# A change to a kernel

A Trainium2 kernel in raw Bass. Each change is traced through the code before it is run; then its result is given, and at the end why.

## The inputs

From the reference program:

~~~python
D_MODEL = 1024
BATCH = 1
SEQ = 1024
DEPTH = 1
D_CONV_A = D_MODEL
D_CONV_B = D_MODEL
K_SHORT = 3
K_CONF = 31
D_IN = 3 * D_CONV_A + 2 * D_CONV_B + 2 * D_MODEL
N_GROUPS = 4
EXPERTS_PER_GROUP = 8
N_EXPERTS = N_GROUPS * EXPERTS_PER_GROUP
TOP_K = 2
D_EXPERT = D_MODEL // 2
BLOCK_ROWS = 128
RMS_EPS = 1e-6
LN_EPS = 1e-5
kernel_name = "hybrid_shortconv_conformer_hmoe_block"
_drawn_inputs = setup_inputs
def setup_inputs(seed: int = 0) -> dict:
    key = jax.random.key(seed)
    ks = jax.random.split(key, 24)
    D, L = D_MODEL, DEPTH
    def nrm(k, shape, scale):
        return jax.random.normal(k, shape, jnp.float32) * scale
    return {
        "x": nrm(ks[0], (BATCH, SEQ, D), 1.0),
        "c": nrm(ks[1], (BATCH, D), 1.0),
        "w_ada": nrm(ks[2], (L, D, 6 * D), 0.5 * D ** -0.5),
        "b_ada": nrm(ks[3], (L, 6 * D), 0.02),
        "g_norm1": 1.0 + nrm(ks[4], (L, D), 0.05),
        "w_in": nrm(ks[5], (L, D, D_IN), D ** -0.5),
        "conv_a": nrm(ks[6], (L, K_SHORT, D_CONV_A), K_SHORT ** -0.5),
        "w_a_out": nrm(ks[7], (L, D_CONV_A, D), D_CONV_A ** -0.5),
        "conv_b": nrm(ks[8], (L, K_CONF, D_CONV_B), K_CONF ** -0.5),
        "b_conv_b": nrm(ks[9], (L, D_CONV_B), 0.02),
        "ln_conv_g": 1.0 + nrm(ks[10], (L, D_CONV_B), 0.05),
        "ln_conv_b": nrm(ks[11], (L, D_CONV_B), 0.02),
        "w_b_out": nrm(ks[12], (L, D_CONV_B, D), D_CONV_B ** -0.5),
        "w_o": nrm(ks[13], (L, D, D), D ** -0.5),
        "g_norm2": 1.0 + nrm(ks[14], (L, D), 0.05),
        "w_router_g": nrm(ks[15], (L, D, N_GROUPS), D ** -0.5),
        "b_router_g": nrm(ks[16], (L, N_GROUPS), 0.01),
        "w_router_e": nrm(ks[17], (L, D, N_EXPERTS), D ** -0.5),
        "b_router_e": nrm(ks[18], (L, N_EXPERTS), 0.01),
        "w_gate": nrm(ks[19], (L, N_EXPERTS, D, D_EXPERT), D ** -0.5),
        "w_up": nrm(ks[20], (L, N_EXPERTS, D, D_EXPERT), D ** -0.5),
        "w_down": nrm(ks[21], (L, N_EXPERTS, D_EXPERT, D), D_EXPERT ** -0.5),
        "g_final": 1.0 + nrm(ks[22], (D,), 0.05),
    }
def setup_inputs(seed=0):
    import zlib
    import numpy as np
    out = dict(_drawn_inputs(seed))
    spreads = {}
    factors = {'b_conv_b': 8.0,
     'ln_conv_g': 6.513,
     'ln_conv_b': 8.0,
     'g_norm2': 3.245,
     'b_router_g': 8.0,
     'b_router_e': 6.962}
    for name, (base, spread) in spreads.items():
        noise = np.random.default_rng([zlib.crc32(name.encode()), seed]).standard_normal(out[name].shape)
        drawn = base * np.exp(spread * noise) if base else spread * noise
        out[name] = __import__('jax').numpy.asarray(drawn.astype(out[name].dtype))
    for name, factor in factors.items():
        out[name] = (out[name] * factor).astype(out[name].dtype)
    return out
~~~

## The kernel

This version passes the check below. Parts that the changes do not touch are left out, as marked.

~~~python
from contextlib import ExitStack
import numpy as np
import concourse.bass as bass
from concourse import mybir
F32 = mybir.dt.float32
F32R = mybir.dt.float32r
I32 = mybir.dt.int32
ALU = mybir.AluOpType
ACT = mybir.ActivationFunctionType
AX_X = mybir.AxisListType.X
P = 128
RMS_EPS = 1e-6
# ... lines 13 to 31 left out
def slab_turn(n):
    j = n - 8 * NK
    slot = j % 3
    before = [8 * NK - 4, 8 * NK - 1, 8 * NK - 2][j] if j < 3 else n - 3
    return slot, 8 * W_PER_ROUND[slot] + j // 3, before
def encoder_block(nc, x, c, w_ada, b_ada, g_norm1, w_in, conv_a, w_a_out, conv_b, b_conv_b, ln_g, ln_b,
                  w_b_out, w_o, g_norm2, w_rg, b_rg, w_re, b_re, w_gate, w_up, w_down, g_final, out):
    S, D = x.shape
    KT = D // P
    NT = S // P
    H = S // 2
    KB, KA = conv_b.shape[0], conv_a.shape[0]
    PAD_B, PAD_A = KB // 2, KA // 2
    NG = w_rg.shape[1]
    NE = w_re.shape[1]
# ... lines 47 to 50 left out
    NBLK = PAIRS // P + NE
    NR = NG + NE
    assert D == S == 1024 and KT == 8 and NT == 8 and F == 512 and NBLK % 2 == 0
    with ExitStack() as ctx:
        base = (nc.sbuf_base + 63) // 64 * 64
        def at(name, offset, shape, dtype):
            return nc.alloc_sbuf_tensor_at(name, shape, dtype, offset=base + offset)
        T4 = 4 * D
        oA, oAl, oB, oBl = 0, 8 * T4, 16 * T4, 24 * T4
        oW = 32 * T4
# ... lines 61 to 84 left out
        w_raw = at("w_raw", oW, [P, 3, KT * P], F32)
        w_hi = at("w_hi", oW + 3 * T4, [P, 3, KT * P], F32R)
        w_lo = at("w_lo", oW + 6 * T4, [P, 3, KT * P], F32R)
        wo_buf = [at(f"wo_raw{i}", oW + o * T4, [P, D], F32) for i, o in enumerate((4, 7, 5, 8))]
        stream = at("stream", oS, [P, 4, D], F32)
        rows = at("rows", oR, [P, 4, D], F32)
        GT1, SH2, A2, GT2 = range(4)
        top = [oM]
        def small(name, shape, dtype=F32):
            n = int(np.prod(shape[1:])) * 4
            t = at(name, top[0], shape, dtype)
            top[0] += (n + 31) // 32 * 32
            return t
        glu_w = S + 2 * PAD_B
        glu = small("glu", [P, glu_w])
        s1 = at("s1", oM, [P, S], F32)
# ... lines 101 to 111 stand in the diff
        msq, root, newt = small("msq", [P, NT]), small("root", [P, NT]), small("newton", [P, NT])
        assert base + top[0] <= nc.sbuf_usable_end, (base + top[0], nc.sbuf_usable_end)
        junk3 = at("junk3", oW, [P, D], F32)
        h2 = at("h2", oW + T4, [P, 2, D], F32)
# ... lines 116 to 121 stand in the diff
        def rt(name, shape, dtype=F32):
            n = int(np.prod(shape[1:])) * 4
            t = at(name, ro[0], shape, dtype)
            ro[0] += (n + 31) // 32 * 32
            assert ro[0] <= oS + T4
# ... lines 127 to 160 left out
        idx_all = at("idx_all", oM + 1280, [P, NBLK + 2], I32)
# ... lines 162 to 174 left out
        xT_hi = at("xT_hi", oX, [P, 2, KT * P], F32R)
        xT_lo = at("xT_lo", oX + 2 * T4, [P, 2, KT * P], F32R)
        y_sb = at("y_sb", oX + 4 * T4, [P, 2, D], F32)
        xg = at("xg", oX + 6 * T4, [P, 2, D], F32)
        sg = at("sg", oX + 8 * T4, [P, F], F32)
        hid = at("hid", oX + 8 * T4 + 2048, [P, F], F32)
        y_last = at("y_last", 0, [P, D], F32)
        assert oX + 8 * T4 + 4096 <= oR
        f_x = [at("f_x0", 4 * 4 * C8, [P, 4, D], F32), at("f_x1", (NCH + 4) * 4 * C8, [P, 4, D], F32)]
        f_o = at("f_o", (2 * NCH + 4) * 4 * C8, [P, 4, D], F32)
        f_junk = at("f_junk", oX + 4 * T4, [P, D], F32)
        ps = ctx.enter_context(nc.psum_tensor("ps", [P, 4, S], F32))
        def dram(name, shape, dtype=F32):
            return nc.dram_tensor(name, shape, dtype, kind="Internal").ap()
        d_a = dram("d_short", [D, S])
        d_g = [dram("d_gate_a", [D, S]), dram("d_gate_b", [D, S])]
# ... lines 191 to 196 stand in the diff
        s_rows_in, s_g2_in, s_wr_in = sem("bias_rows_in"), sem("gfin_in"), sem("router_in")
        st_full = [sem(f"stream_full{i}") for i in range(4)]
# ... lines 199 to 209 left out
        s_conf, s_mean, s_cent, s_sq, s_var = sem("conf_ready"), sem("mean_ps"), sem("centred"), sem("squared"), sem("var_ps")
        s_ln, s_lsig, s_sw, s_bhi, s_blo = sem("ln_t"), sem("ln_sig"), sem("swish"), sem("conf_hi"), sem("conf_lo")
        ev2 = sem("evac_out")
        s_ma, sp_ma = sem("ma_ready"), sem("ma_spilled")
# ... lines 214 to 219 stand in the diff
                                                     sem("logits_ps"), sem("logits_sb"))
        s_exp, s_mask, s_rank, s_tab, s_pos = sem("exp_ready"), sem("mask_ready"), sem("rank_ps"), sem("tab_ready"), sem("pos_ready")
# ... lines 222 to 227 left out
        xg_full = [sem("xg_full0"), sem("xg_full1")]
        t_done, xThi, xTlo = sem("xT_done"), sem("xT_hi_done"), sem("xT_lo_done")
        sgd, hd, a_h = sem("sg_done"), sem("hid_done"), sem("hid_gated")
        ht_ps, ht_hi, ht_lo = sem("hT_ps"), sem("hT_hi_done"), sem("hT_lo_done")
        y_ev, y_st, h2_free, p_step, p_copy, moe_done = sem("y_evac"), sem("y_stored"), sem("h2_free"), sem("pool_step"), sem("pool_copy"), sem("moe_done")
# ... lines 233 to 250 left out
        M_WO = M_G2 + 1
        M_XR = M_WO + 1
        def tile(m):
            return stream[:, m % 4, :]
# ... lines 255 to 268 left out
        WO_SLAB = NK * KT + 2 * KT
# ... lines 270 to 273 left out
        def wait_wo(eng, k):
            if k < 3:
                slot, turn, _ = slab_turn(WO_SLAB + k)
                eng.wait_ge(wr_full[slot], 16 * (turn + 1))
# ... lines 278 to 282 left out
        def _(sp):
            def held(s, value):
                sp.wait_ge(s, value)
                sp.sem_inc(sp_step, 1)
# ... lines 287 to 294 left out
            sp.dma_start(rows[0:1, :, :], b_ada[2:6].unsqueeze(0)).then_inc(s_rows_in, 16)
            sp.wait_ge(s_cols, 2)
            with sp.Fori(0, KT) as ch:
                for kind in range(NK):
# ... lines 299 to 301 left out
                    if kind in (0, 2, 4, 5):
                        q = (0, 2, 4, 5).index(kind)
                        held(st_free[q], ch + M_ADA2 // 4)
                        sp.dma_start(stream[:, q, :], w_ada[bass.ds(ch * P, P), (2 + q) * D:(3 + q) * D]).then_inc(st_full[q], 16)
            def load_slab(n):
                slot, _, before = slab_turn(n)
                sp.wait_ge(w_lo_done, before + 1 + CREDIT_SLAB)
                sp.dma_start(raw3[:, slot], slab_out(n)).then_inc(wr_full[slot], 16)
# ... lines 310 to 314 left out
                load_tile(sp, M_A + k, d_a[k * P:(k + 1) * P, :])
            for j in range(KT):
# ... lines 317 to 322 stand in the diff
                sp.wait_ge(sp_ma, 16 * (j + 1))
                load_tile(sp, M_GB + 2 * j + 1, d_ma[j * P:(j + 1) * P, :])
                if j < KT - 3:
                    load_slab(n0 + KT + 3 + j)
                else:
                    k = j - (KT - 3)
                    slot, _, before = slab_turn(WO_SLAB + k)
                    sp.wait_ge(w_lo_done, before + 1 + CREDIT_SLAB)
                    sp.dma_start(wo_raw(k), w_o[k * P:(k + 1) * P, :]).then_inc(wr_full[slot], 16)
# ... lines 332 to 334 left out
            load_tile(sp, M_G2, g_norm2.partition_broadcast(P).rearrange("p a n -> p (a n)"))
            load_tile(sp, M_WO, w_o[(KT - 1) * P:KT * P, :])
            for i in range(NT):
                load_tile(sp, M_XR + i, x[i * P:(i + 1) * P, :])
                if i == 0:
                    sp.wait_ge(pe_slab, n0 + 2 * KT + CREDIT_SLAB)
                    sp.dma_start(w_r[:, :, 0:NG], w_rg.rearrange("(k p) n -> p k n", p=P)).then_inc(s_wr_in, 16)
                    sp.dma_start(w_r[:, :, NG:NR], w_re.rearrange("(k p) n -> p k n", p=P)).then_inc(s_wr_in, 16)
                    sp.dma_start(b_r[:, 0:NG], b_rg.partition_broadcast(P).rearrange("p a n -> p (a n)")).then_inc(s_wr_in, 16)
                    sp.dma_start(b_r[:, NG:NR], b_re.partition_broadcast(P).rearrange("p a n -> p (a n)")).then_inc(s_wr_in, 16)
            def load_gu(q, e):
                for part, w in ((0, w_gate), (1, w_up)):
                    dst = e_raw[:, q, part * D:(part + 1) * D].rearrange("p (k n) -> p k n", k=2)
                    src = w[bass.ds(e, 1), 2 * q * P:2 * (q + 1) * P, :].rearrange("a (p k) n -> p (a k) n", p=P)
                    sp.dma_start(dst, src).then_inc(e_full[q], 16)
# ... lines 350 to 365 left out
            with sp.Fori(0, NBLK) as b:
                with sp.If(b + 1 < n_blk):
# ... lines 368 to 372 left out
                    with sp.If(n_blk < b + 3):
                        for q in range(4):
                            sp.wait_ge(gu_lo, b * 4 + (4 + q + 1))
                            sp.sem_inc(e_full[q], 32)
# ... lines 377 to 381 left out
            for i in range(NT):
                sp.dma_start(f_x[i // 4][:, i % 4, :], d_x1[i * P:(i + 1) * P, :]).then_inc(x_full[i], 16)
                if i == 0:
                    sp.dma_start(rows[:, SH2, :], g_final.partition_broadcast(P).rearrange("p a n -> p (a n)")).then_inc(s_g2_in, 16)
# ... lines 386 to 391 left out
        def _(pool):
            g = nc.gpsimd
            steps = [0]
            def step(ins):
                steps[0] += 1
                ins.then_inc(s_fill, 1)
                pool.wait_ge(s_fill, steps[0])
            def held(s, value):
                pool.wait_ge(s, value)
                pool.sem_inc(p_step, 1)
# ... lines 402 to 406 left out
            g.memset(rows[:], 0.0).then_inc(s_const, 1)
            pool.wait_ge(s_const, 1)
            pool.wait_ge(s_a1, 1)
            for k in range(1, KT, 2):
                if k >= 3:
                    pool.wait_ge(s_hlo, k - 1)
                g.tensor_scalar(hsc[:, 1, :], xnT[:, k, :], a1[:, k:k + 1], modc[:, 0, k:k + 1], ALU.mult, ALU.add).then_inc(s_hp, 1)
# ... lines 414 to 417 left out
            def channel(ch):
                held(dve_evac, ch * 3 + (3 + CREDIT_DVE_EVAC))
                pool.dma_start(d_a[bass.ds(ch * P, P), :], conv_acc_a[:]).then_inc(sp_a, 16)
                for q in range(2):
                    held(act_evac, ch * 4 + (3 + q + CREDIT_ACT_EVAC))
                    pool.dma_start(d_g[q][bass.ds(ch * P, P), :], gate_st[:, q, :]).then_inc(sp_g[q], 16)
                for spilled, free in ((sp_a, a_free), (sp_g[0], g_free[0]), (sp_g[1], g_free[1])):
                    pool.wait_ge(spilled, ch * 16 + 16)
                    pool.sem_inc(free, 1)
            with pool.Fori(0, KT - 1) as ch:
# ... lines 428 to 430 left out
                g.tensor_tensor(running, running, conf[:, bass.ds(ch * S, S)], ALU.add).then_inc(s_csum, 1)
# ... lines 432 to 435 left out
            for j in range(KT):
# ... lines 437 to 439 left out
                pool.sem_inc(st_free[(M_GA + j) % 4], 1)
# ... lines 441 to 443 left out
            step(g.affine_select(out=tri[:], in_=ones[:], compare_op=ALU.is_gt, fill=0.0, base=0,
# ... lines 445 to 448 left out
            step(g.affine_select(out=tri_i[:], in_=ones[:], compare_op=ALU.is_ge, fill=0.0, base=0,
# ... lines 450 to 454 left out
            pool.sem_inc(s_const, 1)
            for i in range(NT):
                pool.wait_ge(s_x1, i + 1)
                pool.dma_start(d_x1[i * P:(i + 1) * P, :], tile(M_XR + i)).then_inc(sp_x1, 16)
# ... lines 459 to 464 stand in the diff
            step(g.memset(xg[:], 0.0))
            step(g.memset(idx_all[:, NBLK:], 2 * PAIRS))
            pool.wait_ge(s_pos, 1)
            def gather(slot, blk, n_copied):
                g.tensor_copy(g_idx[:, slot:slot + 1], idx_all[:, bass.ds(blk, 1)]).then_inc(p_copy, 1)
                held(p_copy, n_copied)
                g.indirect_dma_start(xg[:, slot, :], None, d_h2, bass.IndirectOffsetOnAxis(ap=g_idx[:, slot:slot + 1], axis=0),
                                     bounds_check=S - 1, oob_is_err=False).then_inc(xg_full[slot], 16)
            def scatter(rows_ap, idx_ap):
# ... lines 474 to 481 stand in the diff
            gather(1, 3, 4)
            g.tensor_copy(s_idx[:, 0:1], idx_all[:, 0:1]).then_inc(p_copy, 1)
            pool.wait_ge(p_copy, 5)
            pool.wait_ge(y_ev, 1 + CREDIT_Y)
            scatter(y_sb[:, 0, :], s_idx[:, 0:1])
            with pool.Fori(0, NBLK // 2 - 1) as pair:
                for s in range(2):
                    b = pair * 2 + (2 + s)
                    with pool.If(b < n_blk):
                        held(t_done, b + 1)
                        gather(s, b + 2, b * 2 + 2)
                        g.tensor_copy(s_idx[:, 1 - s:2 - s], idx_all[:, bass.ds(b - 1, 1)]).then_inc(p_copy, 1)
                        held(p_copy, b * 2 + 3)
                        pool.wait_ge(y_st, b * 16 - 16)
                        pool.sem_inc(y_free, 1)
                        held(y_ev, b + CREDIT_Y)
                        scatter(y_sb[:, 1 - s, :], s_idx[:, 1 - s:2 - s])
            g.tensor_copy(s_last[:], idx_all[:, bass.ds(n_blk - 1, 1)]).then_inc(p_copy, 1)
# ... lines 500 to 505 left out
            pool.sem_inc(moe_done, 1)
        @block.scalar
        def _(act):
# ... lines 509 to 514 left out
            for i in range(NT):
# ... lines 516 to 519 left out
                a.activation(xn[:, i, :], xn[:, i, :], ACT.Copy, scale=rstd[:, i:i + 1]).then_inc(s_xn, 1)
            act.sem_inc(act_evac, CREDIT_ACT_EVAC)
            for q in range(2):
                act.sem_inc(g_free[q], CREDIT_FREE)
            def split(n, slot, full, before):
                act.wait_ge(wr_full[slot], full)
                act.wait_ge(pe_slab, before)
                a.copy(w_hi[:, slot, :], w_raw[:, slot, :]).then_inc(w_hi_done, 1)
# ... lines 528 to 533 left out
            def channel(ch, last):
                for kind in range(NK):
# ... lines 536 to 542 left out
                    if name == "short_c":
                        act.wait_ge(dve_evac, ch * 3 + (2 - 3 + CREDIT_DVE_EVAC))
                        act.wait_ge(pe_slab, n_done)
                        a.copy(c_sb[:], src).then_inc(act_evac, 1)
                    if last and kind == NK - 1:
                        for k in range(KT):
# ... lines 549 to 553 left out
                            a.copy(A_hi[:, k, :], tile(M_A + k)).then_inc(s_ahi, 1)
# ... lines 555 to 567 left out
            def split2(n):
                if n < n0 + 2 * KT:
                    slot, turn, before = slab_turn(n)
# ... lines 571 to 580 left out
            def conf_hi(k):
                act.wait_ge(s_sw, k + 1)
                a.copy(B_hi[:, k, :], (s2 if k % 2 else ln_sw0)[:]).then_inc(s_bhi, 1)
            for j in range(KT):
                split2(n0 + j + 2)
                if j == 1:
                    for q in (GT1, SH2, A2, GT2):
                        act.wait_ge(s_bc, q + 1)
                        a.copy(rows[:, q, :], ps[:, 2 + q % 2, :]).then_inc(s_bcev, 1)
# ... lines 590 to 602 left out
            def wo_hi(k):
# ... lines 604 to 608 left out
                a.copy(B_hi[:, k, :], wo_raw(k)).then_inc(s_ohi, 1)
            for j in range(KT):
                if j == KT - 1:
                    for k in range(KT - 1):
                        wo_hi(k)
                act.wait_ge(s_m, j + 1)
# ... lines 615 to 632 stand in the diff
            a.activation(gsm[:, 5, :], gsm[:, 4, :], ACT.Exp).then_inc(s_exp, 1)
            a.activation(act_warm[:], ident[:, 0:1], ACT.Sigmoid).then_inc(s_warm, 1)
            def gu_split(q, full, before):
# ... lines 636 to 638 left out
                a.copy(e_hi[:, q, :], e_raw[:, q, :]).then_inc(gu_hi, 1)
            def d_split(q, full, before):
                act.wait_ge(e_full[4 + q], full)
# ... lines 642 to 650 stand in the diff
            def gate(par, value, before):
                act.wait_ge(gu_used, value)
# ... lines 653 to 655 left out
            for q in range(4):
                gu_split(q, 32, None)
# ... lines 658 to 664 stand in the diff
            gu_split(3, 64, 4)
            for q in range(2):
                d_split(q, 16, None)
            with act.Fori(0, NBLK // 2) as pair:
                for s in range(2):
                    b, par = pair * 2 + (1 + s), 1 - s
                    with act.If(b < n_blk):
                        x_hi(1 - par, b + 2)
# ... lines 673 to 686 left out
        def _(dve):
            v = nc.vector
            steps = [0]
            def step(ins):
                steps[0] += 1
                ins.then_inc(dv, 1)
                dve.wait_ge(dv, steps[0])
            def held(s, value):
                dve.wait_ge(s, value)
                dve.sem_inc(dve_held, 1)
# ... lines 697 to 701 left out
            dve.sem_inc(dve_evac, CREDIT_DVE_EVAC)
            dve.sem_inc(w_lo_done, CREDIT_SLAB)
            dve.sem_inc(a_free, CREDIT_FREE)
            dve.sem_inc(s_cols, 1)
            def split(slot, n_hi):
                dve.wait_ge(w_hi_done, n_hi)
                v.tensor_tensor(w_lo[:, slot, :], w_raw[:, slot, :], w_hi[:, slot, :].bitcast(F32), ALU.subtract).then_inc(w_lo_done, 1)
            def rms(stage, i):
                n = stage * NT + i + 1
                m, r, t = msq[:, i:i + 1], rstd[:, i:i + 1], newt[:, i:i + 1]
                v.tensor_scalar(m, ss[:, i:i + 1], 1.0 / D, RMS_EPS, ALU.mult, ALU.add).then_inc(s_msq, 1)
# ... lines 713 to 721 left out
            for i in range(NT):
# ... lines 723 to 726 left out
                for q in range(2):
# ... lines 728 to 735 left out
                    dve.sem_inc(st_free[m % 4], 1)
            dve.sem_inc(s_macc, 1)
# ... lines 738 to 744 left out
            dve.sem_inc(s_a1, 1)
# ... lines 746 to 750 left out
            def h_even(k):
                if k >= 2:
                    dve.wait_ge(s_hlo, k - 1)
                v.tensor_scalar(hsc[:, 0, :], xnT[:, k, :], a1[:, k:k + 1], modc[:, 0, k:k + 1], ALU.mult, ALU.add).then_inc(s_h, 1)
            h_even(0)
            for k in range(KT):
# ... lines 757 to 761 left out
                v.tensor_tensor(A_lo[:, k, :], hsc[:, k % 2, :], A_hi[:, k, :].bitcast(F32), ALU.subtract).then_inc(s_hlo, 1)
# ... lines 763 to 768 left out
            def channel(ch, last):
# ... lines 770 to 774 left out
                for kind in range(NK):
# ... lines 776 to 803 left out
                    if kind in (0, 2, 4, 6):
# ... lines 805 to 808 left out
                        dve.sem_inc(st_free[q], 1)
                    if last and kind == NK - 1:
                        for k in range(KT):
                            dve.wait_ge(s_ahi, k + 1)
                            v.tensor_tensor(A_lo[:, k, :], tile(M_A + k), A_hi[:, k, :].bitcast(F32), ALU.subtract).then_inc(s_alo, 1)
                            dve.wait_ge(s_alo, k + 1)
                            dve.sem_inc(st_free[(M_A + k) % 4], 1)
                        split(W_SLOT[k2], ch * NK + (kind + 3))
                    for t in (LAST_TAPS if last else TAPS).get(kind, []):
# ... lines 818 to 822 left out
                        else:
                            if last:
                                dve.wait_ge(s_csum, KT + 1)
                            v.scalar_tensor_tensor(conf[:, bass.ds(ch * S, S)], glu[:, t:t + S], w, conv_acc_b[:],
                                                   ALU.mult, ALU.add).then_inc(s_conf, 1)
# ... lines 828 to 849 left out
            def conf_lo(k):
                dve.wait_ge(s_bhi, k + 1)
                v.tensor_tensor(B_lo[:, k, :], (s2 if k % 2 else ln_sw0)[:], B_hi[:, k, :].bitcast(F32), ALU.subtract).then_inc(s_blo, 1)
            def add_squares(k, other, ready, n):
# ... lines 854 to 856 left out
                v.tensor_tensor(conf_sq[:, k, :], conf_sq[:, k, :], conf_sq[:, other, :], ALU.add).then_inc(s_sqs, 1)
            for j in range(KT):
# ... lines 859 to 862 left out
                if j == 1:
                    dve.wait_ge(s_mean, 1)
                    for k in range(KT):
                        u = conf[:, k * S:(k + 1) * S]
                        v.scalar_tensor_tensor(u, ps[:, 2, :], -1.0, u, ALU.mult, ALU.add).then_inc(s_cent, 1)
# ... lines 868 to 875 left out
                if j == 3:
                    dve.wait_ge(s_cent, KT)
                    dve.wait_ge(s_var, 1)
                    v.tensor_scalar(ps[:, 3, :], ps[:, 3, :], LN_EPS, None, ALU.add).then_inc(s_lnv, 1)
# ... lines 880 to 883 left out
                    step(v.scalar_tensor_tensor(s2[:], s2[:], -0.5, ps[:, 3, :], ALU.mult, ALU.mult))
                    step(v.scalar_tensor_tensor(ps[:, 3, :], s2[:], 1.5, s1[:], ALU.add, ALU.mult))
# ... lines 886 to 891 left out
            def wo_lo(k):
                dve.wait_ge(s_ohi, k + 1)
                v.tensor_tensor(B_lo[:, k, :], wo_raw(k), B_hi[:, k, :].bitcast(F32), ALU.subtract).then_inc(s_olo, 1)
                dve.wait_ge(s_olo, k + 1)
            for j in range(KT):
                if j == KT - 1:
                    for k in range(KT - 1):
# ... lines 899 to 904 stand in the diff
                dve.wait_ge(pe_slab, n0 + KT + j + 1 + CREDIT_SLAB)
                wait_tile(dve, mg)
# ... lines 907 to 912 stand in the diff
                else:
                    dve.wait_ge(s_blo, KT)
                v.tensor_tensor(s2[:], s1[:], tile(mm), ALU.add).then_inc(s_m, 1)
                dve.wait_ge(s_m, j + 1)
                dve.sem_inc(st_free[mm % 4], 1)
                dve.wait_ge(s_mhi, j + 1)
                v.tensor_tensor(A_lo[:, j, :], s2[:], A_hi[:, j, :].bitcast(F32), ALU.subtract).then_inc(s_mlo, 1)
                split2(n0 + KT + j + 2)
            wo_lo(KT - 1)
# ... lines 922 to 929 stand in the diff
                step(v.tensor_tensor(s1[:], ps[:, i % 2, :], rows[:, GT1, :], ALU.mult))
# ... lines 931 to 947 stand in the diff
            def bc(ap, shape):
                return ap.to_broadcast(shape)
# ... lines 950 to 952 left out
            def one_hot(dst, values, best, iota, width, tmp):
                shape = [P, NT, width]
                step(v.tensor_tensor(tmp, values, bc(best.unsqueeze(2), shape), ALU.is_equal))
                step(v.scalar_tensor_tensor(tmp, tmp, -FAR, iota, ALU.mult, ALU.add))
                step(v.tensor_reduce(row(2), tmp, AX_X, ALU.min))
                step(v.tensor_tensor(dst, tmp, bc(row(2).unsqueeze(2), shape), ALU.is_equal))
            lg, lexp = logits[:, :, 0:NG], logits[:, :, NG:NR]
            step(v.tensor_reduce(row(0), lg, AX_X, ALU.max))
            step(v.tensor_tensor(tg[:], lg, bc(row(0).unsqueeze(2), [P, NT, NG]), ALU.subtract))
            dve.sem_inc(s_e, 1)
# ... lines 963 to 975 left out
            dve.sem_inc(s_e, 1)
# ... lines 977 to 982 left out
            dve.sem_inc(s_mask, 1)
# ... lines 984 to 993 left out
            dve.sem_inc(s_nb, 1)
# ... lines 995 to 1006 left out
            for k in range(2):
# ... lines 1008 to 1013 left out
                if k == 0:
# ... lines 1015 to 1018 left out
                    dve.sem_inc(s_cmp, 1)
            dve.wait_ge(s_tabp, 1)
            step(v.tensor_copy(tab[:, NBLK:NBLK + 1], ps[0:1, 1, H + NBLK:H + NBLK + 1]))
            step(v.tensor_scalar(tab[:, NBLK + 1:NBLK + 2], ps[0:1, 1, H + NBLK:H + NBLK + 1], -1.0, None, ALU.add))
            v.tensor_scalar(tab[:, 0:NBLK], ps[0:1, 1, H:H + NBLK], float(NE - 1), None, ALU.min).then_inc(s_tab, 1)
            dve.wait_ge(s_inv, 1)
            step(v.tensor_scalar(no_row[:], ps[:, 2, 0:NBLK], 0.0, 2.0 * PAIRS, ALU.is_equal, ALU.mult))
            step(v.scalar_tensor_tensor(idx_all[:, 0:NBLK], ps[:, 2, 0:NBLK], -1.0, no_row[:], ALU.add, ALU.add))
            v.tensor_copy(w_all[:], ps[:, 2, NBLK:2 * NBLK]).then_inc(s_pos, 1)
            for s, n in ((hd, CREDIT_HID), (y_ev, CREDIT_Y), (y_free, CREDIT_STORE)):
                dve.sem_inc(s, n)
            def gu_split(q, value):
                dve.wait_ge(gu_hi, value)
                v.tensor_tensor(e_lo[:, q, :], e_raw[:, q, :], e_hi[:, q, :].bitcast(F32), ALU.subtract).then_inc(gu_lo, 1)
# ... lines 1033 to 1041 stand in the diff
                dve.wait_ge(a_h, n)
                v.tensor_tensor(hid[:], ps[:, par, F:2 * F], hid[:], ALU.mult).then_inc(hd, 1)
            def h_lo(value):
                dve.wait_ge(ht_hi, value)
                v.tensor_tensor(hT_lo[:].rearrange("p f n -> p (f n)"), ps[:, 3, 0:F],
                                hT_hi[:].rearrange("p f n -> p (f n)").bitcast(F32), ALU.subtract).then_inc(ht_lo, 1)
            def y_out(dst, blk, used):
                dve.wait_ge(d_used, used)
                v.scalar_tensor_tensor(dst, ps[:, 3, :], w_all[:, bass.ds(blk, 1)], rows[:, GT2, :], ALU.mult, ALU.mult).then_inc(y_ev, 1)
            n_blk = dve.value_load(tab[0:1, NBLK:NBLK + 1], min_val=PAIRS // P, max_val=NBLK - 1)
            for q in range(2):
                gu_split(q, q + 1)
# ... lines 1054 to 1060 stand in the diff
            gu_split(3, 8)
            for q in range(2):
                d_split(q, q + 1)
            with dve.Fori(0, NBLK // 2) as pair:
                for s in range(2):
                    b, par = pair * 2 + (1 + s), 1 - s
                    with dve.If(b < n_blk):
                        x_lo(1 - par, b + 2)
# ... lines 1069 to 1089 left out
        def _(pe):
# ... lines 1091 to 1095 left out
            pe.sem_inc(pe_slab, CREDIT_SLAB)
# ... lines 1097 to 1152 left out
            def mean():
                pe.wait_ge(act_evac, CREDIT_ACT_EVAC + 4 * KT)
                for q in (GT1, SH2, A2, GT2):
                    if q >= 2:
                        pe.wait_ge(s_bcev, q - 1)
                    rows_sum(q, 2 + q % 2)
                pe.wait_ge(s_bcev, 3)
# ... lines 1160 to 1162 left out
            def variance():
                pe.wait_ge(s_sqs, 6)
                pe.wait_ge(s_bcev, 4)
                statistic(ps[:, 3, :], [conf_sq[:, 0, :], conf_sq[:, 4, :]], s_var)
            pe.wait_ge(dve_evac, CREDIT_DVE_EVAC + 3 * KT)
            for j in range(KT):
                slot, _, _ = slab_turn(n0 + j)
# ... lines 1170 to 1174 left out
                slab_product(slot, ps[:, j % 2, :], s_alo if j == 0 else None, None, (5, variance) if j == 3 else None).then_inc(pe_slab, 1)
                if j == 1:
                    mean()
            for j in range(KT):
                slot, _, _ = slab_turn(n0 + KT + j)
# ... lines 1180 to 1182 left out
                else:
                    pe.wait_ge(ev2, j - 1)
                for k in range(KT):
                    if j == 0:
                        pe.wait_ge(s_blo, k + 1)
                    for h in range(2):
                        ch_ = slice(h * H, (h + 1) * H)
                        last = three(ps[:, j % 2, ch_], w_hi[:, slot, k * P:(k + 1) * P], w_lo[:, slot, k * P:(k + 1) * P],
                                     B_hi[:, k, ch_], B_lo[:, k, ch_], k == 0, k == KT - 1)
# ... lines 1192 to 1211 stand in the diff
                for k in range(KT):
                    if i == 0:
                        pe.wait_ge(s_olo, k + 1)
                        pe.wait_ge(s_mlo, k + 1)
                    for h in range(2):
                        ch_ = slice(h * H, (h + 1) * H)
                        last = three(ps[:, i % 2, ch_], A_hi[:, k, i * P:(i + 1) * P], A_lo[:, k, i * P:(i + 1) * P],
                                     B_hi[:, k, ch_], B_lo[:, k, ch_], k == 0, k == KT - 1)
                last.then_inc(pe_o, 1)
# ... lines 1221 to 1229 stand in the diff
            t.matmul(ps[:, 0, 0:NT * NE], tri[:], mask[:].rearrange("p i e -> p (i e)"), start=True, stop=False)
            t.matmul(ps[:, 0, 0:NT * NE], ones[:], cum[:, 0:NT, :].rearrange("p i e -> p (i e)"), start=False, stop=True)
            t.matmul(ps[0:NE, 1, 0:1], cum[:, NT, :], ones[:, 0:1], start=True, stop=True).then_inc(s_rank, 1)
            pe.wait_ge(s_nb, 1)
            t.matmul(ps[:, 3, 0:NE], nb_b[:], tri[0:NE, 0:NE], start=True, stop=True).then_inc(s_start, 1)
            t.matmul(ps[0:NE, 3, H:H + 1], tri_i[0:NE, 0:NE], nb_e[:], start=True, stop=True).then_inc(s_pend, 1)
# ... lines 1236 to 1241 left out
            inverse(0)
            pe.wait_ge(s_cmp, 1)
# ... lines 1244 to 1254 stand in the diff
                    last = t.transpose(ps[:, 3, f * P:(f + 1) * P], hid[:, f * P:(f + 1) * P], ident[:])
                last.then_inc(ht_ps, 1)
            def gate_up(q, par, b):
                pe.wait_ge(gu_lo, b * 4 + (q + 1))
                for kk in range(2):
                    k = 2 * q + kk
                    for part in range(2):
                        mv = slice(part * D + kk * F, part * D + (kk + 1) * F)
                        last = three(ps[:, par, part * F:(part + 1) * F], xT_hi[:, par, k * P:(k + 1) * P], xT_lo[:, par, k * P:(k + 1) * P],
                                     e_hi[:, q, mv], e_lo[:, q, mv], k == 0, k == KT - 1)
                last.then_inc(gu_used, 1)
            def down(q, value):
                pe.wait_ge(d_lo, value)
                for kk in range(2):
                    f = 2 * q + kk
                    for h in range(2):
                        ch_ = slice(kk * D + h * H, kk * D + (h + 1) * H)
                        last = three(ps[:, 3, h * H:(h + 1) * H], hT_hi[:, f, :], hT_lo[:, f, :],
                                     e_hi[:, 4 + q, ch_], e_lo[:, 4 + q, ch_], f == 0, f == FT - 1)
                last.then_inc(d_used, 1)
            n_blk = pe.value_load(tab[0:1, NBLK:NBLK + 1], min_val=PAIRS // P, max_val=NBLK - 1)
# ... lines 1276 to 1283 stand in the diff
                for s in range(2):
                    b, par = pair * 2 + (1 + s), 1 - s
                    with pe.If(b < n_blk):
                        pe.wait_ge(xg_full[1 - par], pair * 16 + 32)
                        pe.wait_ge(xTlo, b + 1)
                        rows_transpose(1 - par)
# ... lines 1290 to 1308 left out
def kernel(**inputs):
# ... lines 1310 to 1323 left out
    S, D = arrays["in_x_dram"].shape
# ... lines 1325 to 1328 left out
~~~

## The check

Each version is built for the chip and then run in the instruction-level simulator with its race detector on. The run must end, and the outputs must be finite and agree with the reference within bounds. A version can fail by a data race, a semaphore race, a deadlock, NaN or inf, wrong values, a read of memory that it has not written, or a refusal by the build. The simulator fills memory that was never written with NaN and refuses most reads of bytes that still belong to an earlier tile.

## Change 1, to the kernel above

~~~diff
--- before.py
+++ after.py
@@ -101,11 +101,14 @@
         s2 = small("s2", [P, S])
         ident = small("ident", [P, P])
         ones = small("ones", [P, P])
+        mrow = at("mrow", top[0], [3 * KT, P], F32)
         mean_w = small("mean_w", [P, P])
         cols = small("cols", [P, KT, N_ROWS])
         colc = small("colc", [P, N_ROWS])
+        mod2c = at("mod2c", top[0], [P, 3, KT], F32)
         modc = small("modc", [P, 2, KT])
         a1 = small("a1", [P, KT])
+        a2c = at("a2c", top[0], [P, KT], F32)
         sig_c = small("sig_c", [P, KT])
         ss = small("ss", [P, NT])
         rstd = small("rstd", [P, NT])
@@ -116,6 +119,10 @@
         w_r = at("w_r", oW + 3 * T4, [P, KT, NR], F32)
         b_r = at("b_r", oW + 3 * T4 + 2048, [P, NR], F32)
         logits = at("logits", oW + 3 * T4 + 4096, [P, NT, NR], F32)
+        w_r2 = at("w_r2", oW + 3 * T4 + 2240, [P, KT, NR], F32)
+        w_sh = at("w_sh", oW + 3 * T4 + 5248, [P, KT, NR], F32)
+        cst = at("cst", oW + 3 * T4 + 6400, [P, NR], F32)
+        x1T_last = at("x1T_last", oB, [P, S], F32)
         tri = at("tri", oW + 3 * T4 + 8192, [P, P], F32)
         onesr = ones
         ro = [oW + 3 * T4 + 8192 + 512]
@@ -191,6 +198,7 @@
         d_ma = dram("d_ma", [D, S])
         d_x1 = dram("d_x1", [S, D])
         d_h2 = dram("d_h2", [S, D])
+        d_mod2 = dram("d_mod2", [2, D])
         def sem(name):
             return ctx.enter_context(nc.semaphore(name))
         s_par, s_const, s_fill = sem("params_in"), sem("const_ready"), sem("const_steps")
@@ -214,6 +222,8 @@
         s_m, s_mhi, s_mlo = sem("m_f32"), sem("m_hi"), sem("m_lo")
         s_bc, s_bcev = sem("rows_ps"), sem("rows_act")
         s_ohi, s_olo = sem("wo_hi"), sem("wo_lo")
+        s_mod2, s_modT, s_modTev, s_wr2, s_cst, s_cstev = (sem("mod2_rows"), sem("mod2T_ps"), sem("mod2T_sb"), sem("w_r2_ready"),
+                                                           sem("cst_ps"), sem("cst_sb"))
         s_bk, wo_full = sem("last_out_slab_k"), [sem(f"wo_full{i}") for i in range(4)]
         pe_o, s_x1, s_ss3, s_h2 = sem("pe_o"), sem("x1_ready"), sem("ssq3"), sem("h2_ready")
         sp_x1, sp_h2, s_h2T, s_h2Tc, s_lg, s_lgev = (sem("x1_spilled"), sem("h2_spilled"), sem("h2T_ps"), sem("h2T_sb"),
@@ -317,6 +327,14 @@
                 sp.wait_ge(sp_g[0], 16 * (j + 1))
                 load_tile(sp, M_GA + j, d_g[0][j * P:(j + 1) * P, :])
                 load_slab(n0 + 3 + j)
+                if j == KT - 2:
+                    sp.wait_ge(s_bcev, 3)
+                    sp.wait_ge(s_var, 1)
+                    sp.dma_start(d_mod2.unsqueeze(0), rows[0:1, SH2:A2 + 1, :]).then_inc(s_mod2, 16)
+                    sp.dma_start(mrow[2 * KT:3 * KT, :], g_norm2.rearrange("a (k p) -> (a k) p", p=P)).then_inc(s_mod2, 16)
+                if j == KT - 1:
+                    sp.wait_ge(s_mod2, 32)
+                    sp.dma_start(mrow[0:2 * KT, :], d_mod2.rearrange("q (k p) -> (q k) p", p=P)).then_inc(s_mod2, 16)
             for j in range(KT):
                 sp.wait_ge(sp_g[1], 16 * (j + 1))
                 load_tile(sp, M_GB + 2 * j, d_g[1][j * P:(j + 1) * P, :])
@@ -459,6 +477,8 @@
                 pool.wait_ge(s_h2, i + 1)
                 pool.dma_start(d_h2[i * P:(i + 1) * P, :], h2[:, i % 2, :]).then_inc(sp_h2, 16)
                 pool.wait_ge(sp_x1, 16 * (i + 1))
+                if i < NT - 4:
+                    pool.wait_ge(s_h2T, i + 1)
                 pool.sem_inc(st_free[(M_XR + i) % 4], 1)
                 pool.wait_ge(sp_h2, 16 * (i + 1))
                 pool.sem_inc(h2_free, 1)
@@ -474,8 +494,10 @@
                 g.indirect_dma_start(d_x1, bass.IndirectOffsetOnAxis(ap=idx_ap, axis=0), rows_ap, None,
                                      bounds_check=S - 1, oob_is_err=False, compute_op=ALU.add).then_inc(y_st, 16)
             n_blk = pool.value_load(tab[0:1, NBLK:NBLK + 1], min_val=PAIRS // P, max_val=NBLK - 1)
-            gather(0, 0, 1)
-            gather(1, 1, 2)
+            for slot in range(2):
+                g.indirect_dma_start(xg[:, slot, :], None, d_h2, bass.IndirectOffsetOnAxis(ap=idx_all[:, slot:slot + 1], axis=0),
+                                     bounds_check=S - 1, oob_is_err=False).then_inc(xg_full[slot], 16)
+                pool.sem_inc(p_copy, 1)
             pool.wait_ge(t_done, 1)
             gather(0, 2, 3)
             pool.wait_ge(t_done, 2)
@@ -615,18 +637,21 @@
                 a.copy(A_hi[:, j, :], s2[:]).then_inc(s_mhi, 1)
                 split2(n0 + KT + j + 2)
             wo_hi(KT - 1)
-            def h2_copy(i):
+            def x1T_copy(i):
                 act.wait_ge(s_h2T, i + 1)
-                if i >= 1:
-                    act.wait_ge(s_lg, i)
-                a.copy(s2[:], ps[:, 2, :]).then_inc(s_h2Tc, 1)
+                if i == NT - 1:
+                    a.copy(x1T_last[:], ps[:, 0, :]).then_inc(s_h2Tc, 1)
+                else:
+                    if i >= 1:
+                        act.wait_ge(s_lg, i)
+                    a.copy(s2[:], ps[:, 2, :]).then_inc(s_h2Tc, 1)
             for i in range(NT):
                 act.wait_ge(s_x1, i + 1)
                 a.activation(junk3[:], tile(M_XR + i), ACT.Square, accum_out=ss[:, i:i + 1]).then_inc(s_ss3, 1)
                 take_root(1, i)
                 if i >= 1:
-                    h2_copy(i - 1)
-            h2_copy(NT - 1)
+                    x1T_copy(i - 1)
+            x1T_copy(NT - 1)
             act.wait_ge(s_e, 1)
             a.activation(tg[:], tg[:], ACT.Exp).then_inc(s_exp, 1)
             act.wait_ge(s_e, 2)
@@ -642,9 +667,9 @@
                 if before is not None:
                     act.wait_ge(d_used, before)
                 a.copy(e_hi[:, 4 + q, :], e_raw[:, 4 + q, :]).then_inc(d_hi, 1)
-            def x_hi(slot, value):
+            def x_hi(slot, value, bank=2):
                 act.wait_ge(t_done, value)
-                a.copy(xT_hi[:, slot, :], ps[:, 2, :]).then_inc(xThi, 1)
+                a.copy(xT_hi[:, slot, :], ps[:, bank, :]).then_inc(xThi, 1)
             def h_hi(value):
                 act.wait_ge(ht_ps, value)
                 a.copy(hT_hi[:].rearrange("p f n -> p (f n)"), ps[:, 3, 0:F]).then_inc(ht_hi, 1)
@@ -658,7 +683,7 @@
             act.wait_ge(s_tab, 1)
             n_blk = act.value_load(tab[0:1, NBLK:NBLK + 1], min_val=PAIRS // P, max_val=NBLK - 1)
             x_hi(0, 1)
-            x_hi(1, 2)
+            x_hi(1, 2, 1)
             for q in range(3):
                 gu_split(q, 64, q + 1)
             gate(0, 4, None)
@@ -899,6 +924,7 @@
                         wo_lo(k)
                     wait_tile(dve, M_G2)
                     dve.wait_ge(s_bcev, 4)
+                    dve.wait_ge(s_mod2, 32)
                     step(v.scalar_tensor_tensor(rows[:, A2, :], rows[:, A2, :], 1.0, tile(M_G2), ALU.add, ALU.mult))
                     dve.sem_inc(st_free[M_G2 % 4], 1)
                 mg, mm = M_GB + 2 * j, M_GB + 2 * j + 1
@@ -907,6 +933,10 @@
                 step(v.tensor_tensor(s1[:], ps[:, j % 2, :], tile(mg), ALU.mult))
                 dve.sem_inc(ev2, 1)
                 dve.sem_inc(st_free[mg % 4], 1)
+                if j == 2:
+                    dve.wait_ge(s_modT, 1)
+                    step(v.tensor_copy(mod2c[:].rearrange("p q k -> p (q k)"), ps[:, 2, 0:3 * KT]))
+                    dve.sem_inc(s_modTev, 1)
                 wait_tile(dve, mm)
                 if j >= 1:
                     dve.wait_ge(s_mlo, j)
@@ -922,8 +952,13 @@
             dve.sem_inc(st_free[M_WO % 4], 1)
             def logits_evac(i):
                 dve.wait_ge(s_lg, i + 1)
+                raw = ps[:, 3, 0:NR] if i < NT - 1 else ps[:, 3, H:H + NR]
+                v.scalar_tensor_tensor(logits[:, i, :], raw, rstd[:, i:i + 1], cst[:], ALU.mult, ALU.add).then_inc(s_lgev, 1)
+            def router_weights():
                 dve.wait_ge(s_wr_in, 64)
-                v.tensor_tensor(logits[:, i, :], ps[:, 3, 0:NR], b_r[:], ALU.add).then_inc(s_lgev, 1)
+                step(v.scalar_tensor_tensor(a2c[:], mod2c[:, 1, :], 1.0, mod2c[:, 2, :], ALU.add, ALU.mult))
+                v.tensor_tensor(w_r2[:], w_r[:], a2c[:].unsqueeze(2).to_broadcast([P, KT, NR]), ALU.mult).then_inc(s_wr2, 1)
+                v.tensor_tensor(w_sh[:], w_r[:], mod2c[:, 0, :].unsqueeze(2).to_broadcast([P, KT, NR]), ALU.mult).then_inc(s_wr2, 1)
             for i in range(NT):
                 xt = tile(M_XR + i)
                 dve.wait_ge(pe_o, i + 1)
@@ -931,17 +966,23 @@
                 dve.sem_inc(ev2, 1)
                 wait_tile(dve, M_XR + i)
                 v.tensor_tensor(xt, s1[:], xt, ALU.add).then_inc(s_x1, 1)
+                if i == 2:
+                    dve.wait_ge(s_cst, 1)
+                    step(v.tensor_tensor(cst[:], ps[:, 3, H:H + NR], b_r[:], ALU.add))
+                    dve.sem_inc(s_cstev, 1)
                 if i >= 2:
                     logits_evac(i - 2)
                 dve.wait_ge(s_ss3, i + 1)
                 step(rms(1, i))
+                if i == NT - 1:
+                    logits_evac(NT - 2)
                 if i >= 2:
                     dve.wait_ge(h2_free, i - 1)
-                    dve.wait_ge(s_h2T, i - 1)
                 hh = h2[:, i % 2, :]
                 step(v.scalar_tensor_tensor(hh, xt, rstd[:, i:i + 1], rows[:, A2, :], ALU.mult, ALU.mult))
                 v.tensor_tensor(hh, hh, rows[:, SH2, :], ALU.add).then_inc(s_h2, 1)
-            logits_evac(NT - 2)
+                if i == 0:
+                    router_weights()
             logits_evac(NT - 1)
             dve.wait_ge(s_lgev, NT)
             dve.wait_ge(s_const, 2)
@@ -1033,9 +1074,9 @@
             def d_split(q, value):
                 dve.wait_ge(d_hi, value)
                 v.tensor_tensor(e_lo[:, 4 + q, :], e_raw[:, 4 + q, :], e_hi[:, 4 + q, :].bitcast(F32), ALU.subtract).then_inc(d_lo, 1)
-            def x_lo(slot, value):
+            def x_lo(slot, value, bank=2):
                 dve.wait_ge(xThi, value)
-                v.tensor_tensor(xT_lo[:, slot, :], ps[:, 2, :], xT_hi[:, slot, :].bitcast(F32), ALU.subtract).then_inc(xTlo, 1)
+                v.tensor_tensor(xT_lo[:, slot, :], ps[:, bank, :], xT_hi[:, slot, :].bitcast(F32), ALU.subtract).then_inc(xTlo, 1)
             def hidden(par, n):
                 dve.wait_ge(sgd, n)
                 v.tensor_tensor(hid[:], ps[:, par, 0:F], sg[:], ALU.mult).then_inc(a_h, 1)
@@ -1054,7 +1095,7 @@
             x_lo(0, 1)
             for q in range(2, 4):
                 gu_split(q, q + 1)
-            x_lo(1, 2)
+            x_lo(1, 2, 1)
             for q in range(3):
                 gu_split(q, 4 + q + 1)
             hidden(0, 1)
@@ -1192,20 +1233,36 @@
                     if j == KT - 1 and k < KT - 1:
                         last.then_inc(s_bk, 1)
                 last.then_inc(pe_slab, 1)
-            def h2_transpose(i):
-                pe.wait_ge(s_h2, i + 1)
-                if i >= 1:
+                if j == 1:
+                    pe.wait_ge(s_mod2, 48)
+                    t.transpose(ps[:, 2, 0:3 * KT], mrow[:], ident[0:3 * KT, 0:3 * KT]).then_inc(s_modT, 1)
+            def x1_transpose(i):
+                pe.wait_ge(s_x1, i + 1)
+                if i == NT - 1:
+                    pe.wait_ge(ev2, KT + NT - 1)
+                elif i >= 1:
                     pe.wait_ge(s_h2Tc, i)
+                else:
+                    pe.wait_ge(s_modTev, 1)
+                dst = ps[:, 0 if i == NT - 1 else 2, :]
                 for k in range(KT):
-                    last = t.transpose(ps[:, 2, k * P:(k + 1) * P], h2[:, i % 2, k * P:(k + 1) * P], ident[:])
+                    last = t.transpose(dst[:, k * P:(k + 1) * P], tile(M_XR + i)[:, k * P:(k + 1) * P], ident[:])
                 last.then_inc(s_h2T, 1)
             def router(i):
+                if i == 0:
+                    pe.wait_ge(s_wr2, 2)
+                    for k in range(KT):
+                        last = t.matmul(ps[:, 3, H:H + NR], ones[:], w_sh[:, k, :], start=(k == 0), stop=(k == KT - 1))
+                    last.then_inc(s_cst, 1)
                 pe.wait_ge(s_h2Tc, i + 1)
-                pe.wait_ge(s_wr_in, 64)
-                if i >= 1:
+                x1T = s2 if i < NT - 1 else x1T_last
+                dst = ps[:, 3, 0:NR] if i < NT - 1 else ps[:, 3, H:H + NR]
+                if i == NT - 1:
+                    pe.wait_ge(s_cstev, 1)
+                elif i >= 1:
                     pe.wait_ge(s_lgev, i)
                 for k in range(KT):
-                    last = t.matmul(ps[:, 3, 0:NR], s2[:, k * P:(k + 1) * P], w_r[:, k, :], start=(k == 0), stop=(k == KT - 1))
+                    last = t.matmul(dst, x1T[:, k * P:(k + 1) * P], w_r2[:, k, :], start=(k == 0), stop=(k == KT - 1))
                 last.then_inc(s_lg, 1)
             for i in range(NT):
                 pe.wait_ge(ev2, KT - 1 + i)
@@ -1221,9 +1278,9 @@
                 if i >= 2:
                     router(i - 2)
                 if i >= 1:
-                    h2_transpose(i - 1)
+                    x1_transpose(i - 1)
+            x1_transpose(NT - 1)
             router(NT - 2)
-            h2_transpose(NT - 1)
             router(NT - 1)
             pe.wait_ge(s_mask, 1)
             pe.wait_ge(ev2, KT + NT)
@@ -1244,11 +1301,11 @@
             t.matmul(ps[0:1, 1, H:H + NBLK + 1], ones[0:NE, 0:1], cmp_b[:], start=True, stop=True).then_inc(s_tabp, 1)
             inverse(1).then_inc(s_inv, 1)
             pe.wait_ge(s_pos, 1)
-            def rows_transpose(slot):
+            def rows_transpose(slot, bank=2):
                 for k in range(KT):
                     pair_k = xg[:, slot, k // 2 * 2 * P:(k // 2 + 1) * 2 * P].rearrange("t (p w) -> t w p", w=2)
                     cols_k = pair_k[:, k % 2, :]
-                    last = t.transpose(ps[:, 2, k * P:(k + 1) * P], cols_k, ident[:])
+                    last = t.transpose(ps[:, bank, k * P:(k + 1) * P], cols_k, ident[:])
                 last.then_inc(t_done, 1)
             def hidden_transpose():
                 for f in range(FT):
@@ -1276,8 +1333,8 @@
             pe.wait_ge(xg_full[0], 16)
             rows_transpose(0)
             pe.wait_ge(xg_full[1], 16)
+            rows_transpose(1, 1)
             pe.wait_ge(xTlo, 1)
-            rows_transpose(1)
             for q in range(4):
                 gate_up(q, 0, 0)
             with pe.Fori(0, NBLK // 2) as pair:
~~~

### Trace

1. Hunks in order.
 - Allocation: `mrow` (24 partitions x 512 B) over `mean_w`; `mod2c` (96 B) over `modc` and `a1`; `a2c` (32 B) over `sig_c`.
 - Router area: `w_r2`, `w_sh`, `cst` added; `x1T_last` at `oB`.
 - DRAM `d_mod2`; six semaphores.
 - SP: two DMAs at j = 6 and one at j = 7 on `s_mod2`.
 - Pool: an `s_h2T` wait before freeing a stream slot for i < 4; the first two gathers read `idx_all` directly.
 - ACT: `x1T_copy`, the last one from `ps[:, 0]`; `x_hi` gets a bank argument.
 - DVE: a wait on `s_mod2`, the `mod2c` evacuation at j = 2, `router_weights`, `cst`, fused logits; `logits_evac(6)` moved before h2(7); `x_lo` bank.
 - PE: transpose of `mrow`, transposes of x1 instead of h2, the `cst` matmul, reordered tail; `rows_transpose(1, 1)` moved ahead of the `xTlo` wait.

2. Do the aliased sizes fit? `modc` is 2*8*4 = 64 B and `a1` is 32 B, both padded to 32, so `mod2c` ends exactly at `sig_c`, and `a2c` is exactly `sig_c`. The router area, relative to `oW + 3*T4`: `w_r` 0..1152, `b_r` 2048..2192, `w_r2` 2240..3392, `logits` 4096..5248, `w_sh` 5248..6400, `cst` 6400..6544, `tri` 8192. Nothing overlaps. No `top[0]` growth.

3. Are the old tenants of these bytes finished? `modc` and `a1` feed `hsc` only in the printed lines, which precedes the slabs. `w_r2` lies in `w_hi` slot 0; `w_sh` and `cst` lie in slot 1 and in `wo_buf[0]`. `router_weights` waits `s_wr_in` 64, and those DMAs follow SP's `pe_slab, n0 + 2 * KT + CREDIT_SLAB`. ACT's `wo_raw` reads precede `s_ohi`, which `wo_lo` waits for. Closed.

4. `mrow` over `mean_w`: SP at j = 6 waits `s_var`, raised by the variance statistic, after the mean statistic in PE order. The Trainium skill's TensorE page says matmuls complete in program order, so both uses are finished. SP has already issued slab n0 + 9 there, while variance runs at PE j = 3, so no cycle forms.

5. Does the spill catch the raw A2 row? It waits `s_bcev` 3, covering GT1, SH2, A2. DVE changes A2 only after `s_mod2` 32, the total of both first DMAs, and the third is issued only after SP itself saw 32. No increment can be mistaken for another. The `b_ada` slice is [2:6], so rows 1 and 2 are shift and scale. `mrow` rows 0..7 are shift, 8..15 scale, 16..23 g: 24 rows, all written before `s_mod2` 48.

6. PE transpose after second-loop j = 1 writes `ps[:, 2, 0:24]`. Could LN still use that bank? PE j = 0 waits `s_blo` for all eight k, so LN has finished. DVE reads it at j = 2 after `s_modT`; `x1_transpose(0)` waits `s_modTev`. PE is waiting on SP at that point, and SP's j = 7 work depends on earlier splits and slot frees, not on this PE step.

7. Router mathematics: h2 = x1*rstd*a2 + sh. Thus logits = rstd * (x1 @ (w_r*a2)) + sum(sh*w_r) + b. The `(k p)` layout of `w_r` matches `mod2c[p, q, k]`. The `ones` matmul puts the constant on every partition. Only fp32 rounding order changes, which leaves a small risk of a routing flip.

8. First trips. PE i = 1: `x1_transpose(0)`. ACT i = 1: after `take_root(1, 1)`, copy 0. DVE i = 0: `router_weights` after h2(0), with SP loading the router right after tile 0. PE i = 2: matmuls, then `s_wr2` 2, then `cst` into `ps[:, 3, H:]`, then `router(0)` with `s_h2Tc` 1. DVE i = 2: `s_cst`, then `logits_evac(0)`. All producers precede. `cst` is in bank 7 and the normal logits in bank 6, so `start=True` does not interfere.

9. Middle trip i = 4. DVE waits `h2_free` 3; Pool trip 2 now needs `s_h2T` 3, from PE trip 3 after `router(1)`, which needs copy 1 and `s_lgev` 1. DVE did `logits_evac(1)` at i = 3. No cycle. Tile 4 overwrites slot of tile 0 only after `s_h2T` 1, so PE has finished reading.

10. Last trip. DVE i = 7: evac 5, `rms(1, 7)`, then evac 6 waits `s_lg` 7. ACT can pass `take_root(1, 7)` because rms comes first, and then does copy 6. PE does `x1_transpose(7)`, which needs `s_x1` 8 and `ev2` 15. The 15th increment frees `ps[:, 0]` after i = 6. Then `router(6)` needs `s_lgev` 6, already given. It resolves.

11. Pool does not wait `s_h2T` for i = 4..7; could `xg` memset or later tables overwrite stream tiles still read by PE? Offsets of `oX` are left out, so take the overlap as possible. Pool's memset follows `s_h2` 8; h2(7) follows `logits_evac(6)`, hence `s_lg` 7, hence `router(6)`, issued after `x1_transpose(7)` on PE. PE program-order completion closes this suspicion.

12. `x1T_last` over `oB`: ACT writes after `s_h2T` 8, behind every output matmul. `router(7)` waits `s_h2Tc` 8 and writes bank 7, after `s_cstev`; DVE may read bank 6 meanwhile. ACT splits expert weights only after its `s_e` waits, which follow these logits. The later matmul into `ps[:, 0]` follows ACT's read through `s_h2Tc`.

13. h2 reuse: PE no longer reads h2, so dropping DVE's `s_h2T` wait leaves only Pool's DMA, covered by `h2_free`.

14. Gathers: `idx_all` columns 0 and 1 are [P, 1] I32, complete at `s_pos`. The two `sem_inc`s give p_copy 2, so the next copy makes 3 as `gather(0, 2, 3)` expects. `p_step` loses two increments; its other increments sit under a runtime `If`, and no printed line waits for it.

15. `rows_transpose(1, 1)` writes `ps[:, 1]`. DVE's table reads precede the steps leading to `s_pos`, which PE has waited; VectorE's queue is strict FIFO. ACT and DVE both read bank argument 1. Loop b = 1 waits `xTlo` 2 before `gate_up` overwrites `ps[:, 1]`. `gate_up(q, 0, 0)` uses `ps[:, 0]`, after `xTlo` 1. Closed.

16. Operands: `logits_evac` reads one PSUM tensor and SBUF `cst`, with an SBUF fp32 scalar; all start at partition 0. Transpose of [24, 128] uses a 24x24 identity. Legal.

17. No fault found. The riskiest new access is PE reading stream tiles 4..7 with Pool reusing memory; evac 6 ahead of h2(7) closes it. What remains is unseen aliases and rounding in routing. The forecast is a pass.

Verdict before the run: it passes the check (chance of passing: 87 in 100).

### Result

The version passed the check. It also gave the right result on a Trainium2 chip.

## Why change 1 passed

A near version failed with a data race:

~~~text
RaceCondition: Single-core race (core 0)
WRITE(xT_hi_152) without proper synchronization with prior op READ(xT_hi_152) which is PE instruction #4124, but this WRITE is only synchronized with PE instructions through #4111.
Prior Instruction I-5596 :  PE Matmult out=[dt.float32@ps_set+512:[[4096, 128], [1, 512]]] in=[dt.float32r@e_lo_151_set+1024:[[12288, 128], [1, 512]], dt.float32r@xT_hi_152_set:[[2048, 128], [1, 128]]] start_tensor_calc=False stop_tensor_calc=False tile_size=(128, 128) tile_position=(0, 0) 
[cut]
~~~

From that version to this one:

~~~diff
--- before.py
+++ after.py
@@ -1335,4 +1335,5 @@
             pe.wait_ge(xg_full[1], 16)
             rows_transpose(1, 1)
+            pe.wait_ge(xTlo, 1)
             for q in range(4):
                 gate_up(q, 0, 0)
~~~

The easiest place to break is the last hunk of change 1, which swaps the second row transpose with `pe.wait_ge(xTlo, 1)`. In the old kernel that wait kept `rows_transpose(1)` off `ps[:, 2]`. With `rows_transpose(1, 1)` writing another bank, that reason has gone, yet the wait still orders `gate_up(q, 0, 0)` behind `x_hi(0, 1)` and `x_lo(0, 1)`, which fill slot 0 of `xT_hi` and `xT_lo`.

No other printed wait does this. `gate_up` itself waits only `gu_lo`, and DVE raises `gu_lo` to 2 before it runs `x_lo(0, 1)`. The near version lacks the line. Its message shows PE reading `xT_hi_152` at offset 0 with `e_lo_151_set+1024`, writing `ps_set+512`: slot 0, k = 0, the up part, inside `gate_up(0, 0, 0)`. The flagged WRITE is likely ACT's copy in `x_hi(0, 1)`, which waits only `t_done` 1 and so is ordered with PE only through an earlier transpose, #4111, not #4124. The matmul could therefore read slot 0 before it is filled.

With the line restored, `xTlo` 1 implies that both halves exist. The deciding rule, from the code and the message, is that a consumer must be ordered behind its operand's producer, here by the wait on `xTlo`, which follows both `x_hi(0, 1)` and `x_lo(0, 1)`.

The trace in hindsight. The forecast was right. Step 15 decided it with "`gate_up(q, 0, 0)` uses `ps[:, 0]`, after `xTlo` 1". It names the right wait, but ties it to the PSUM bank and does not say that the wait also covers the first reads of `xT_hi` and `xT_lo` slot 0. Step 17 named the stream tiles as the riskiest access instead. Step 14 is false in one detail: not all other increments of `p_step` sit under a runtime `If`, since `gather(0, 2, 3)`, `gather(1, 3, 4)` and `channel` call `held` outside one; no printed line waits for `p_step`, so the forecast does not suffer. Step 11 treated an overlap through the left-out offset of `oX` as possible and closed it through PE order. The passing runs settle the doubts of steps 7 and 17 on routing flips and unseen aliases for the tested inputs only; other inputs were not run.

To carry over. When a buffer or bank is split so that a wait no longer guards its reuse, check whether that same wait also orders a later consumer behind the data's producer before moving or dropping it; here `pe.wait_ge(xTlo, 1)` had both duties.
